# A change to a kernel

A Trainium2 kernel in raw Bass. Each change is traced through the code before it is run; then its result is given, and at the end why.

## The inputs

From the reference program:

~~~python
D_MODEL = 1024
BATCH = 1
SEQ = 2048
DEPTH = 1
CHUNK = 64
RET_HEADS = 4
RET_DK = 128
RET_DV = 128
GDN_HEADS = 4
GDN_DK = 128
GDN_DV = 128
CONV_WIDTH = 4
D_FF = 4 * D_MODEL
ROPE_BASE = 10000.0
NORM_EPS = 1e-6
RET_QK_W = RET_HEADS * RET_DK
RET_W = RET_HEADS * RET_DV
GDN_QK_W = GDN_HEADS * GDN_DK
GDN_W = GDN_HEADS * GDN_DV
MIX_W = RET_W + GDN_W
CONV_CH = 2 * GDN_QK_W + GDN_W
D_IN = 2 * RET_QK_W + 2 * RET_W + 2 * GDN_QK_W + 2 * GDN_W + 2 * GDN_HEADS
N_MOD = 6
kernel_name = "hybrid_retention_gdn_adaln_block"
_drawn_inputs = setup_inputs
def setup_inputs(seed: int = 0) -> dict:
    key = jax.random.key(seed)
    ks = jax.random.split(key, 20)
    f32 = jnp.float32
    nrm = lambda k, shape, s: jax.random.normal(k, shape, f32) * s
    dt = jnp.exp(jax.random.uniform(ks[7], (DEPTH, GDN_HEADS), f32, np.log(1e-3), np.log(1e-1)))
    return {
        "x": nrm(ks[0], (BATCH, SEQ, D_MODEL), 1.0),
        "c": nrm(ks[1], (BATCH, D_MODEL), 1.0),
        "ada_w": nrm(ks[2], (DEPTH, D_MODEL, N_MOD * D_MODEL), 0.5 * D_MODEL ** -0.5),
        "ada_b": nrm(ks[3], (DEPTH, N_MOD * D_MODEL), 0.02),
        "norm_mix_w": 1.0 + nrm(ks[4], (DEPTH, D_MODEL), 0.02),
        "w_in": nrm(ks[5], (DEPTH, D_MODEL, D_IN), D_MODEL ** -0.5),
        "conv_w": nrm(ks[6], (DEPTH, CONV_WIDTH, CONV_CH), CONV_WIDTH ** -0.5),
        "a_log": jnp.log(jax.random.uniform(ks[8], (DEPTH, GDN_HEADS), f32, 1.0, 16.0)),
        "dt_bias": dt + jnp.log(-jnp.expm1(-dt)),
        "ret_norm_w": 1.0 + nrm(ks[9], (DEPTH, RET_W), 0.02),
        "gdn_norm_w": 1.0 + nrm(ks[10], (DEPTH, GDN_DV), 0.02),
        "w_out": nrm(ks[11], (DEPTH, MIX_W, D_MODEL), MIX_W ** -0.5),
        "norm_mlp_w": 1.0 + nrm(ks[12], (DEPTH, D_MODEL), 0.02),
        "w_ff1": nrm(ks[13], (DEPTH, D_MODEL, D_FF), D_MODEL ** -0.5),
        "w_ff2": nrm(ks[14], (DEPTH, D_FF, D_MODEL), D_FF ** -0.5),
        "norm_final_w": 1.0 + nrm(ks[15], (D_MODEL,), 0.02),
    }
def setup_inputs(seed=0):
    import zlib
    import numpy as np
    out = dict(_drawn_inputs(seed))
    spreads = {}
    factors = {'norm_mix_w': 8.0,
     'a_log': 2.884,
     'ret_norm_w': 28.47,
     'gdn_norm_w': 27.304,
     'norm_mlp_w': 21.592,
     'norm_final_w': 7.884}
    for name, (base, spread) in spreads.items():
        noise = np.random.default_rng([zlib.crc32(name.encode()), seed]).standard_normal(out[name].shape)
        drawn = base * np.exp(spread * noise) if base else spread * noise
        out[name] = __import__('jax').numpy.asarray(drawn.astype(out[name].dtype))
    for name, factor in factors.items():
        out[name] = (out[name] * factor).astype(out[name].dtype)
    return out
~~~

## The kernel

This version passes the check below. Parts that the changes do not touch are left out, as marked.

~~~python
from contextlib import ExitStack
import numpy as np
import concourse.bass as bass
from concourse import mybir
ACT = mybir.ActivationFunctionType
ALU = mybir.AluOpType
AX = mybir.AxisListType
F32 = mybir.dt.float32
F32R = mybir.dt.float32r
P = 128
D = 1024
SEQ = 2048
NT = 512
NB = SEQ // NT
KT = D // P
HEADS = 4
# ... lines 17 to 21 left out
DK = 128
TAPS = 4
HIST = TAPS - 1
UNIT = 8
GK, GQ, GV, RK, RQ, RV, RG, GZ = range(UNIT)
FFG = 4
NG = FF // P // FFG
NRAW = 2
HALVES = 4
LEVELS = 7
SLOTS = 64
PAR_MASK = 32
PAR = PAR_MASK + P
(C_RETW, C_GDNW, C_QDEC, C_KDEC, C_SDEC) = range(12, 17)
GSTEPS = 19
RING = 4
PROJ, OUT, FF1, FF2 = range(4)
def dense_plan():
# ... lines 40 to 45 left out
    for n in range(UNITS + 1):
# ... lines 47 to 50 left out
        elif n == UNITS:
            new = [(OUT, b - 1, j, 0) for j in range(KT)]
            one, two = zip(*[ff(b - 1, g) for g in range(NG)])
# ... lines 54 to 58 left out
        elif u == 0:
            o = [(OUT, b - 1, j, 0) for j in range(KT)]
            one, two = ff(b - 1, 0)
            new = p[0:4] + o + p[4:8] + one + two
            per = [3] * SLOTS
        elif u < HEADS - 1:
            new = []
            for g in (2 * u - 1, 2 * u):
                one, two = ff(b - 1, g)
                at = 0 if g % 2 else 4
# ... lines 69 to 84 left out
TILES, WINDOWS = dense_plan()
TILE_AT = {t: g for g, t in enumerate(TILES)}
def steps(n, s):
    first, per = WINDOWS[n]
    at = first + sum(per[:s])
# ... lines 90 to 97 left out
GROUP_OF, TAKEN = [], []
for _tile in TILES:
    GROUP_OF.append(len(TAKEN))
    _kind, _b, _x, _y = _tile
    if _kind == PROJ:
        TAKEN.append(("proj_evac", UNIT * _b + _x + 1))
    elif _kind == OUT:
        TAKEN.append(("out_evac", KT * _b + _x + 1))
    elif _kind == FF1:
        TAKEN.append(("ff1_evac", NG * FFG * _b + FFG * _x + _y + 1))
    else:
        TAKEN.append(("ff2_evac", 2 * NG * FFG * _b + 2 * FFG * _x + 2 * _y + 1))
# ... lines 110 to 115 stand in the diff
RING_AT = {}
for _b in range(NB):
    if _b + 1 < NB:
# ... lines 119 to 123 left out
RING_USES = sorted(RING_AT, key=RING_AT.get)
def ring_free(at):
    kind, b, j = RING_USES[at]
    if kind == "sq":
        return "sq_ready", KT * NORM["h", b] + j + 1
    if kind == "xn":
        return "xn_ready", KT * SPLIT["h", b] + j + 1
    return "ms_lo", (2 * HEADS - 1) * b + j + 1
# ... lines 132 to 140 stand in the diff
front_start conv_steps tanh_k tanh_q tanh_v tanh_rg tanh_gz y_k y_q y_v y_rg y_gz
swap_k swap_q rot_cos_k rot_sin_k rot_cos_q rot_sin_q rot_k rot_q
# ... lines 143 to 146 left out
negc_ready gfac gvar rvar silu_v mod_steps gates_done kd_ready ks_out r_ready tr_out vnew_ready upd_out g_state o2_out
ro_steps rsq rpow ro_t go_steps gsq gpow go_t
mix_r mix_g mix_l mr_kept mg_kept ring0 ring1 ring2 ring3 ms_hi ms_lo
o_ready o_dma0 o_dma1 o_dma2 o_dma3 x1_in x1_lo_in x1_hi_in
""".split()
def build(nc, xT, w_all, w_gate, ada_w, c_col, ada_b, norms, par, masks, cos, sin, gate_par, out):
    ctx = ExitStack()
    with ctx:
        def sb(name, shape, dt=F32):
# ... lines 156 to 163 stand in the diff
        hid = sb("hid", [P, 2, FFG, NT], F32R)
        ffs = sb("ffs", [P, 2, NT])
        ffr = sb("ffr", [P, NT])
        xr = sb("xr", [P, RING, NT])
        late_hidden = nc.sbuf_tensor("hid_late", [P, 2, FFG, NT], F32R)
        hid_late = late_hidden.__enter__()
        late_hidden.__exit__(None, None, None)
        mixing = sb("mixing", [P, 16, NT])
        (yk, sqk, sqq, gs, LT, orr, th, swp,
         yq, yv, knat, kT, vnat, Dm, attn, og) = (mixing[:, i, :] for i in range(16))
        T, U, X, Lm, bD = yk, yv, sqk, sqq, gs
# ... lines 175 to 182 left out
        io = sb("io", [P, 4, NT])
        row1 = sb("row1", [P, NT])
        cs = sb("cs", [P, 2, NT])
        consts = sb("consts", [P, 4, P])
        lmask = sb("lmask", [P, LEVELS, P])
        para = sb("para", [P, HEADS, PAR])
        gb = sb("gb", [P, 2, HEADS, 2 * SUB])
        states = sb("states", [P, 2, HEADS, P])
        hist = sb("hist", [P, HEADS, 3 * HIST])
# ... lines 192 to 197 stand in the diff
        mod = ab[:, 0:48]
        A1, B1, GA, A2, B2, GM, WF = (ab[:, 48 + i * KT:48 + (i + 1) * KT] for i in range(7))
        ccol = ab[:, 104:112]
        adab = ab[:, 112:160]
        nrm = small[:, 0:24]
# ... lines 203 to 213 left out
        scol = small[:, 208:216]
        acc = ctx.enter_context(nc.psum_tensor("acc", [P, 2, 512], F32))
        pm = ctx.enter_context(nc.psum_tensor("pm", [P, 6, 512], F32))
        bA, bB, bC, bD_, bE, bF = (pm[:, i, :] for i in range(6))
# ... lines 218 to 236 left out
        sqrow, dg = row1[:, :], io[:, 2, :]
        gateT = io[:, 3, :]
# ... lines 239 to 251 stand in the diff
            return hid_late if b == NB - 1 and g % 2 else hid
        def ring_in(key):
            at = RING_AT[key]
            return RINGSEM[at % RING], 16 * (at // RING + 1), xr[:, at % RING, :]
        @block.sync
        def _(e):
            e.dma_start(ab[:, 104:112], c_col).then_inc(S["mod_par_in"], 16)
            e.dma_start(ab[:, 112:160], ada_b).then_inc(S["mod_par_in"], 16)
            e.dma_start(nrm, norms).then_inc(S["mod_par_in"], 16)
            e.dma_start(gpar, gate_par).then_inc(S["mod_par_in"], 16)
            e.dma_start(consts[:, :, :], masks[:, 0:4, :]).then_inc(S["const_in"], 16)
            e.dma_start(wg[:, :, :], w_gate).then_inc(S["const_in"], 16)
            def load(g):
# ... lines 265 to 287 stand in the diff
                g, k = divmod(d, KT)
                kind, b, i, y = TILES[g]
                half = k // 4
                local = 2 * g + half
# ... lines 292 to 295 left out
                if kind == FF2:
                    first, last = k % 4 == 0, k % 4 == 3
                    group += half
                if first and group >= 2:
                    name, count = TAKEN[group - 2]
# ... lines 301 to 308 stand in the diff
                        e.wait_ge(S["ms_lo"], (2 * HEADS - 1) * b + k + 1)
                    elif i == 0:
                        e.wait_ge(S["mix_l"], 2 * (b + 1))
# ... lines 312 to 318 stand in the diff
                        e.wait_ge(S["hid_lo"], NG * FFG * b + FFG * i + k + 1)
                bank = acc[:, group % 2, :]
                slot = local % HALVES
                at = k % 4
                whi = w2[:, 0, slot, at * P:(at + 1) * P]
                wlo = w2[:, 1, slot, at * P:(at + 1) * P]
                e.matmul(bank, whi, x[:, 0, :], start=first, stop=False)
                e.matmul(bank, whi, x[:, 1, :], start=False, stop=False)
# ... lines 327 to 329 left out
            def column_sums(n, bank):
                e.wait_ge(S["sq_added"], (KT - 1) * (n + 1))
                for t in range(SUB):
                    m = e.matmul(bank[:, 2 * t:2 * t + 2], sub(sqrow, t), ones[:, 0:2], start=True, stop=True)
                m.then_inc(S["colsum_ready"], 1)
            def row_everywhere(n, bank):
# ... lines 336 to 342 stand in the diff
                    m = e.matmul(bank[0:8, :], wgs[:, 0, k, :], hT[:, 1, k, :], start=False, stop=k == KT - 1)
                m.then_inc(S["gate_rows"], 1)
            def gate_columns(m, bank):
                e.wait_ge(S["gate_copied"], m + 1)
                turn(bank, gateT).then_inc(S["gate_out"], 1)
            def four(bank, lhs, rhs):
# ... lines 349 to 355 left out
            def mix(n, s):
                u = n % HEADS
                if s == 8:
                    e.wait_ge(S["gstrict"], n + 1)
                    for t in range(SUB):
                        m = e.matmul(sub(bA, t), sub(gs, t), upper, start=True, stop=True)
                    m.then_inc(S["d_out"], 1)
                    for j, mask in enumerate((upper, strict, ones)):
                        m = e.matmul(bB[:, 4 * j:4 * j + 4], mask, decay_of(n), start=True, stop=True)
                    m.then_inc(S["gc_out"], 1)
# ... lines 366 to 371 stand in the diff
                        e.wait_ge(S["row_kept"], count)
                    turn(bC, rot[:, 0, :])
                    turn(bD_, pr[:, RV - RK, :]).then_inc(S["rt_out"], 1)
                if s == 11:
# ... lines 376 to 382 left out
                    turn(bB, yv).then_inc(S["gt_out"], 1)
                if s == 13:
                    e.wait_ge(S["rot_q"], n + 1)
                    e.wait_ge(S["d_exp"], n + 1)
                    four(bA, rot[:, 0, :], rot[:, 1, :]).then_inc(S["s_out"], 1)
# ... lines 388 to 396 left out
                if s in (16, 19, 23, 27):
                    t = (16, 19, 23, 27).index(s)
                    e.wait_ge(S["r_state"], SUB * n + t)
                    e.matmul(sub(bC, t), sub(rot[:, 1, :], t), s_ret(n), start=True, stop=True).then_inc(S["r_cross"], 1)
# ... lines 401 to 418 left out
                if 24 <= s <= 44 and s % 4 == 0:
# ... lines 420 to 426 left out
                    if l < LEVELS - 1:
                        four(bB, U, X).then_inc(S["y_out"], 1)
                    else:
                        four(bF, X, U).then_inc(S["y_out"], 1)
                if s == 36:
                    e.wait_ge(S["ro_steps"], 6 * n + 6)
                    turn(bC, orr).then_inc(S["ro_t"], 1)
                if s in range(46, 62, 4):
# ... lines 435 to 438 left out
                    e.matmul(sub(bB, t), sub(kT, t), s_gdn(n), start=True, stop=True).then_inc(S["ks_out"], 1)
# ... lines 440 to 444 left out
                if s in range(49, 65, 4):
                    t = (s - 49) // 4
                    e.wait_ge(S["vnew_ready"], SUB * n + t + 1)
                    if t == 0:
                        e.wait_ge(S["kd_ready"], n + 1)
                        e.wait_ge(S["ro_steps"], 6 * n + 6)
                        if u == 0 and n:
                            e.wait_ge(S["xn_ready"], KT * (SPLIT["m", n // HEADS - 1] + 1))
# ... lines 453 to 455 left out
                    e.matmul(sub(bA, t), sub(attn, t), rv_[:, 1, :], start=True, stop=True).then_inc(S["o2_out"], 1)
            def turned_out(n):
# ... lines 458 to 480 stand in the diff
            for n in range(UNITS + 1):
                b, u = n // HEADS, n % HEADS
                for s in range(SLOTS):
# ... lines 484 to 501 left out
                    if u == 2 and b + 1 < NB:
                        if s == 40:
                            e.wait_ge(S["mix_r"], n + 1)
                            column_sums(NORM["h", b + 1], bC)
                        if s == 43:
                            row_everywhere(NORM["h", b + 1], bC)
                    if u == 3 and b + 1 < NB:
                        if s == 29:
                            e.wait_ge(S["ro_steps"], 6 * n + 2)
# ... lines 511 to 516 stand in the diff
        def _(e):
            def hi(local):
                tile = local // 2
                e.wait_ge(RAWSEM[tile % NRAW], 16 * (tile // NRAW + 1))
                if local >= HALVES:
                    e.wait_ge(S["w_used"], local - HALVES + 1)
                e.activation(w2[:, 0, local % HALVES, :], raw[:, tile % NRAW, local % 2 * NT:(local % 2 + 1) * NT],
                             ACT.Copy).then_inc(S["w_hi"], 1)
            def square(n, j, x):
                kind, b = NORMS[n]
                if j == 0 and n:
                    e.wait_ge(S["colsum_ready"], n)
                    before, at = NORMS[n - 1]
                    if before == "f":
                        e.wait_ge(S["o_ready"], KT * (at + 1))
                    else:
                        e.wait_ge(S["xn_ready"], KT * (SPLIT[before, at] + 1))
# ... lines 534 to 537 left out
                    e.wait_ge(S["sq_added"], (KT - 1) * n + j - 2)
                dst = sqrow if j == 0 else io[:, j % 2, :]
                e.activation(dst, x, ACT.Square).then_inc(S["sq_ready"], 1)
# ... lines 541 to 547 stand in the diff
                e.activation(dst[:, 0, j, :], io[:, 2 + j % 2, :], ACT.Copy).then_inc(S["h_hi"], 1)
            def next_h(b, j):
                if j == 0:
                    e.wait_ge(S["w_used"], used((PROJ, HEADS * b - 1, UNIT - 1, 0)))
                modulated(SPLIT["h", b], hT, A1, B1, j)
# ... lines 553 to 558 stand in the diff
                e.activation(gu, gu, ACT.Exp, scale=-1.0).then_inc(S["gate_exp"], 1)
                e.activation(gbt, gbt, ACT.Exp, scale=-1.0).then_inc(S["gate_exp"], 1)
            def evac(g):
                _, n, i, _ = TILES[g]
# ... lines 563 to 608 left out
            def ring_load(kind, b, j):
                key = (kind, b, j)
                at = RING_AT[key]
                if at >= RING:
                    name, count = ring_free(at - RING)
                    e.wait_ge(S[name], count)
# ... lines 615 to 621 left out
                    e.dma_start(dst, mixed_kept[b, j]).then_inc(sem, 16)
                else:
                    e.dma_start(dst, xT[b, :, j, :]).then_inc(sem, 16)
# ... lines 625 to 630 stand in the diff
            def front(m, s):
                if s == 41:
                    e.wait_ge(S["proj_evac"], UNIT * m + RK + 1)
                    e.wait_ge(S["rot_q"], m)
                    e.wait_ge(S["r_upd"], m)
                    e.activation(swp[0:64, :], pr[64:128, 0, :], ACT.Copy).then_inc(S["swap_k"], 1)
                    e.activation(swp[64:128, :], pr[0:64, 0, :], ACT.Copy).then_inc(S["swap_k"], 1)
                if s == 44:
                    e.wait_ge(S["conv_steps"], 12 * m + 4)
                    e.activation(tanh_at[GV], conv_at[GV], ACT.Tanh, scale=0.5).then_inc(S["tanh_v"], 1)
                if s == 47:
                    e.wait_ge(S["proj_evac"], UNIT * m + RQ + 1)
                    e.wait_ge(S["rot_k"], m + 1)
                    e.activation(swp[0:64, :], pr[64:128, 1, :], ACT.Copy).then_inc(S["swap_q"], 1)
                    e.activation(swp[64:128, :], pr[0:64, 1, :], ACT.Copy).then_inc(S["swap_q"], 1)
                if s == 48:
                    e.wait_ge(S["conv_steps"], 12 * m + 8)
                    e.wait_ge(S["y_out"], (LEVELS - 1) * m)
                    e.activation(tanh_at[GQ], conv_at[GQ], ACT.Tanh, scale=0.5).then_inc(S["tanh_q"], 1)
                if s == 53:
                    e.wait_ge(S["conv_steps"], 12 * m + 12)
                    e.wait_ge(S["mr_kept"], 16 * m)
                    e.activation(tanh_at[GK], conv_at[GK], ACT.Tanh, scale=0.5).then_inc(S["tanh_k"], 1)
            def mix(n, s):
                u = n % HEADS
                if s == 8:
                    e.wait_ge(S["d_out"], n + 1)
                    e.activation(Dm, bA, ACT.Exp).then_inc(S["d_exp"], 1)
# ... lines 659 to 682 left out
                if 22 <= s <= 42 and s % 4 == 2:
                    l = (s - 22) // 4 + 1
                    if l > 1:
                        e.wait_ge(S["y_out"], (LEVELS - 1) * n + l - 1)
                        e.wait_ge(S["t_turned"], (LEVELS - 2) * n + l - 1)
                        e.activation(U, bF, ACT.Copy).then_inc(S["u_turned"], 1)
                    e.wait_ge(S["x_out"], (LEVELS - 1) * n + l)
                    e.activation(X, bE, ACT.Copy).then_inc(S["x_ready"], 1)
# ... lines 691 to 693 left out
                if s == 38:
                    e.wait_ge(S["mix_r"], n + 1)
                    e.dma_start(mixed_kept[n // HEADS, u], ymix).then_inc(S["mr_kept"], 16)
                if s in range(47, 63, 4):
# ... lines 698 to 701 left out
                    e.activation(rv_[:, 1, :], sub(bE, t), ACT.Copy,
                                 scale=beta_of(n)[:, t:t + 1]).then_inc(S["vnew_ready"], 1)
# ... lines 704 to 707 left out
            e.activation(scol, ccol, ACT.Exp, scale=-1.0).then_inc(S["silu_c"], 1)
            e.activation(negA, gpar[:, 0:4], ACT.Exp).then_inc(S["silu_c"], 1)
            e.wait_ge(S["const_in"], 32)
            e.activation(wgs[:, 0, :, :], wg[:, :, :], ACT.Copy).then_inc(S["wg_split"], 1)
# ... lines 712 to 733 stand in the diff
                    for d in steps(n, s):
                        dense(d)
# ... lines 736 to 741 left out
                    if u == 0 and b >= 2 and s in (7, 8, 9):
                        for j in {7: (0, 1, 2, 3), 8: (4, 5), 9: (6, 7)}[s]:
                            e.wait_ge(S["o_ready"], KT * (b - 2) + j + 1)
                            e.dma_start(out[b - 2, :, j, :], io[:, j % 4, :]).then_inc(OSEM[j % 4], 16)
                            if j == 3:
                                e.dma_start(x1[:, 0:4, :], xT[b - 1, :, 0:4, :]).then_inc(S["x1_lo_in"], 16)
                            if j == 7:
                                e.dma_start(x1[:, 4:8, :], xT[b - 1, :, 4:8, :]).then_inc(S["x1_hi_in"], 16)
# ... lines 750 to 752 left out
                    if u == 2 and b + 1 < NB:
# ... lines 754 to 756 left out
                        if 10 <= s < 10 + 3 * KT and (s - 10) % 3 == 0:
                            j = (s - 10) // 3
                            sem, count, x = ring_in(("sq", b + 1, j))
                            e.wait_ge(sem, count)
# ... lines 761 to 773 left out
                    if u == 3:
                        if s == 0 and b + 1 < NB:
# ... lines 776 to 781 left out
                            e.dma_start(cs[:, 0, :], cos[b + 1]).then_inc(S["cs_in"], 16)
                            e.dma_start(cs[:, 1, :], sin[b + 1]).then_inc(S["cs_in"], 16)
                        if b and b + 1 < NB and s < 4:
# ... lines 785 to 790 stand in the diff
                            mixed_high(b, s - 54)
                        if 57 <= s < 60:
# ... lines 793 to 795 left out
            for j in range(KT):
                e.wait_ge(S["o_ready"], KT * (NB - 1) + j + 1)
                e.dma_start(out[NB - 1, :, j, :], io[:, j % 4, :]).then_inc(OSEM[j % 4], 16)
# ... lines 799 to 801 left out
        def _(e):
            one = 1.0
            def scaled_sums(n, bank):
                e.wait_ge(S["colsum_ready"], n + 1)
                e.tensor_scalar(ms, bank[:, 0:2 * SUB:2], 1.0 / D, EPS, ALU.mult, ALU.add).then_inc(S["ms_ready"], 1)
# ... lines 807 to 809 left out
            def add_square(n, j):
# ... lines 811 to 813 left out
                e.tensor_tensor(sqrow, sqrow, io[:, j % 2, :], ALU.add).then_inc(S["sq_added"], 1)
            def normed(hn, row, j, x):
                if j >= 2:
                    e.wait_ge(S["hf_ready"], KT * hn + j - 1)
                e.tensor_tensor(io[:, j % 2, :], x, row, ALU.mult).then_inc(S["xn_ready"], 1)
            def next_normed(b, j):
                if j == 0:
                    e.wait_ge(S["row_kept"], KEPT["h", b])
                sem, count, x = ring_in(("xn", b, j))
# ... lines 823 to 892 left out
            def front(m, s):
                u = m % HEADS
                if s == 39:
                    e.wait_ge(S["proj_evac"], UNIT * m + 3)
                    e.wait_ge(S["conv_steps"], 12 * m)
                    h3 = hist[:, u, :].rearrange("p (a c) -> p a c", a=3)
                    e.tensor_scalar(pg[:, :, 0:HIST], h3, one, None, ALU.mult).then_inc(S["front_start"], 1)
                    e.wait_ge(S["front_start"], 2 * m + 1)
                    e.tensor_scalar(h3, pg[:, :, NT:NT + HIST], one, None, ALU.mult).then_inc(S["front_start"], 1)
                    e.wait_ge(S["front_start"], 2 * m + 2)
                    conv(m, 0, GV, (0, 1))
                if s == 41:
                    conv(m, 0, GV, (2, 3))
                if s == 42:
                    e.wait_ge(S["lvl_mask"], (LEVELS - 1) * m)
                    conv(m, 1, GQ, (0, 1))
                if s == 43:
                    conv(m, 1, GQ, (2, 3))
                    e.wait_ge(S["cs_in"], 32 + 32 * (m // HEADS))
                if s == 45:
                    rotate(m, 0, S["swap_k"], S["rot_sin_k"], S["rot_cos_k"], S["rot_k"])
                if s == 47:
                    e.wait_ge(S["x_out"], (LEVELS - 1) * m)
                    conv(m, 2, GK, (0, 1))
                if s == 51:
                    conv(m, 2, GK, (2, 3))
                if s == 52:
                    rotate(m, 1, S["swap_q"], S["rot_sin_q"], S["rot_cos_q"], S["rot_q"])
                if s == 55:
                    twice_silu(S["tanh_k"], m, yk, tanh_at[GK], conv_at[GK], S["y_k"])
# ... lines 923 to 1056 left out
            def dense(d):
# ... lines 1058 to 1079 left out
                if kind == FF2 and k % 4 == 3:
# ... lines 1081 to 1087 left out
                    e.scalar_tensor_tensor(out=x1[:, o, :], in0=acc[:, (GROUP_OF[g] + k // 4) % 2, :],
                                           scalar=GM[:, o:o + 1], in1=x1[:, o, :], op0=ALU.mult,
                                           op1=ALU.add).then_inc(S["ff2_evac"], 1)
                    if i == NG - 1 and o >= 2:
                        add_square(NORM["f", b], o - 1)
            e.memset(mhalf, -0.5).then_inc(S["host_consts"], 1)
            e.memset(states[:, :, :, :], 0.0).then_inc(S["host_consts"], 1)
            e.memset(hist[:, :, :], 0.0).then_inc(S["host_consts"], 1)
            e.wait_ge(S["silu_c"], 2)
            e.wait_ge(S["mod_par_in"], 64)
            e.tensor_scalar(negA, negA, -1.0, None, ALU.mult).then_inc(S["silu_v"], 1)
            e.tensor_scalar(scol, scol, one, None, ALU.add).then_inc(S["silu_v"], 1)
# ... lines 1100 to 1130 stand in the diff
            scaled_sums(0, bB)
# ... lines 1132 to 1155 stand in the diff
            e.wait_ge(S["lmask_in"], 16)
            twice_silu(S["tanh_q"], 0, yq, tanh_at[GQ], conv_at[GQ], S["y_q"])
            twice_silu(S["tanh_v"], 0, yv, tanh_at[GV], conv_at[GV], S["y_v"])
            for n in range(UNITS + 1):
                b, u = n // HEADS, n % HEADS
                for s in range(SLOTS):
# ... lines 1162 to 1180 left out
                    if u == 0 and b >= 2 and s in (8, 9):
                        for j in (4, 5) if s == 8 else (6, 7):
# ... lines 1183 to 1188 stand in the diff
                            add_square(m, KT - 1)
                        if s == 34:
# ... lines 1191 to 1213 left out
                    if u == 3 and b + 1 < NB:
                        if b == 0 and s == 0:
                            for j in range(2, KT):
# ... lines 1217 to 1222 stand in the diff
                            gates(b + 1, 2 * (s - 31), bD_)
                            gates(b + 1, 2 * (s - 31) + 1, bD_)
            f = NORM["f", NB - 1]
            add_square(f, KT - 1)
            scaled_sums(f, bC)
            diagonal(f)
            keep_row(f, bC)
# ... lines 1230 to 1232 left out
        def _(e):
            def lo(local):
                tile = local // 2
                e.wait_ge(S["w_hi"], local + 1)
                e.tensor_tensor(w2[:, 1, local % HALVES, :], raw[:, tile % NRAW, local % 2 * NT:(local % 2 + 1) * NT],
                                w2[:, 0, local % HALVES, :].bitcast(F32), ALU.subtract).then_inc(S["w_lo"], 1)
# ... lines 1239 to 1241 left out
            def low_part(hn, dst, j):
                e.wait_ge(S["h_hi"], KT * hn + j + 1)
                e.tensor_tensor(dst[:, 1, j, :], io[:, 2 + j % 2, :], dst[:, 0, j, :].bitcast(F32),
                                ALU.subtract).then_inc(S["h_lo"], 1)
            def hidden_low(b, g, i):
                e.wait_ge(S["hid_hi"], NG * FFG * b + FFG * g + i + 1)
                e.tensor_tensor(hidden(b, g)[:, 1, i, :], ffs[:, i % 2, :], hidden(b, g)[:, 0, i, :].bitcast(F32),
                                ALU.subtract).then_inc(S["hid_lo"], 1)
# ... lines 1250 to 1259 left out
            def front(m, s):
                if s == 40:
                    e.wait_ge(S["r_cross"], SUB * m)
                    e.wait_ge(S["proj_evac"], UNIT * m + RK + 1)
                    e.wait_ge(S["cs_in"], 32 + 32 * (m // HEADS))
                    e.tensor_tensor(rot[:, 0, :], pr[:, 0, :], cs[:, 0, :], ALU.mult).then_inc(S["rot_cos_k"], 1)
                if s == 42:
                    e.wait_ge(S["proj_evac"], UNIT * m + RQ + 1)
                    e.tensor_tensor(rot[:, 1, :], pr[:, 1, :], cs[:, 0, :], ALU.mult).then_inc(S["rot_cos_q"], 1)
                if s == 57:
                    e.wait_ge(S["gates_done"], m // HEADS + 1)
                    e.wait_ge(S["lt_ready"], m)
                    e.tensor_tensor(by_sub(gs), over_subs(strict), over_tokens(decay_of(m)), ALU.mult).then_inc(S["gstrict"], 1)
            def mix(n, s):
# ... lines 1274 to 1285 left out
                if 18 <= s <= 38 and s % 4 == 2:
# ... lines 1287 to 1289 left out
                    else:
                        e.wait_ge(S["x_out"], (LEVELS - 1) * n + l - 1)
                    e.tensor_tensor(by_sub(Lm), by_sub(LT), over_subs(lmask[:, l, :]), ALU.mult).then_inc(S["lvl_mask"], 1)
# ... lines 1293 to 1303 left out
            e.wait_ge(S["lmask_in"], 16)
            e.wait_ge(S["host_consts"], 3)
# ... lines 1306 to 1319 stand in the diff
                    for d in steps(n, s):
                        dense(d)
# ... lines 1322 to 1351 left out
def constants():
    r = np.arange(P)
    f = np.float32
    masks = np.zeros((P, 4 + LEVELS, P), f)
# ... lines 1356 to 1365 left out
    cos, sin = np.cos(ang).T, np.sin(ang).T
    cos = np.concatenate([cos, cos]).astype(f).reshape(P, NB, NT).transpose(1, 0, 2)
    sin = np.concatenate([-sin, sin]).astype(f).reshape(P, NB, NT).transpose(1, 0, 2)
    par = np.zeros((P, HEADS, PAR), f)
    s, c = r[:, None], r[None, :]
    for h in range(HEADS):
        lg = np.log(1.0 - 2.0 ** (-5.0 - h))
        scale = DK ** -0.5
# ... lines 1374 to 1379 left out
def layout(x, c, ada_w, ada_b, norm_mix_w, w_in, conv_w, a_log, dt_bias, ret_norm_w, gdn_norm_w, w_out,
           norm_mlp_w, w_ff1, w_ff2, norm_final_w):
    masks, cos, sin, par = constants()
    def cols(v):
# ... lines 1384 to 1389 left out
    for u in range(HEADS):
        for i in range(UNIT):
            at = first[i] + u * P
# ... lines 1393 to 1395 left out
    for g in range(NG):
        for i in range(FFG):
            at = (g * FFG + i) * P
            stream.append(tile(w1[:, at:at + P]))
        rows = w2[g * FFG * P:(g + 1) * FFG * P].reshape(FFG, P, KT, P)
        for i in range(FFG):
            part = rows[:, :, 2 * i:2 * i + 2, :]
# ... lines 1403 to 1405 left out
        for slot, which in ((GK, 1), (GQ, 0), (GV, 2)):
# ... lines 1407 to 1438 left out
~~~

## The check

Each version is built for the chip and then run in the instruction-level simulator with its race detector on. The run must end, and the outputs must be finite and agree with the reference within bounds. A version can fail by a data race, a semaphore race, a deadlock, NaN or inf, wrong values, a read of memory that it has not written, or a refusal by the build. The simulator fills memory that was never written with NaN and refuses most reads of bytes that still belong to an earlier tile. The race detector takes semaphore waits and drains, with what follows from them, as order. Queue order serves between TensorE's matmuls and transposes, except in the row-tile case below; on another engine it does not order a compute instruction's write after an earlier compute instruction's read, whatever the distance. It also counts as data races, when nothing orders them, two engines on one PSUM bank and 32-partition quadrant, reads included; two matmuls from different row tiles of one tiling mode into one bank and quadrant; and two Pool instructions in which different Q7 cores both read or both write the same 16 partitions, the cores being counted from each operand's start partition. A wait on an engine's compute instruction covers its earlier compute instructions. Most reads of SBUF or PSUM bytes last written under another tensor's name are refused, padding included.

## Change 1, to the kernel above

~~~diff
--- before.py
+++ after.py
@@ -110,6 +110,8 @@
         TAKEN.append(("ff2_evac", 2 * NG * FFG * _b + 2 * FFG * _x + 2 * _y + 2))
 NORMS = [("h", 0), ("h", 1), ("m", 0), ("h", 2), ("f", 0), ("m", 1), ("h", 3), ("f", 1), ("m", 2), ("f", 2), ("m", 3),
          ("f", 3)]
+LATE_ADA = 2 * KT
+ADA_SLOTS = (6, 10, 21, 25, 29, 33, 37, 41)
 NORM = {x: i for i, x in enumerate(NORMS)}
 SPLIT = {x: i for i, x in enumerate(x for x in NORMS if x[0] != "f")}
 KEPT = {x: i + 1 for i, x in enumerate(x for x in NORMS[1:] if x[0] != "m")}
@@ -132,9 +134,9 @@
 SEMAPHORES = """
 const_in lmask_in cs_in par_in mod_par_in host_consts
 raw0 raw1 w_hi w_lo w_used
-ada0 ada1 ada2 ada3 silu_c ada_sums mod_cols mod_ready
+ada0 ada1 ada2 ada3 late0 late1 late2 late3 silu_c ada_parts ada_sums mod_used mod_cols mod_ready
 sq_ready sq_added colsum_ready ms_ready rstd_ready diag_ready row_ready row_kept xn_ready
-hf_ready h_hi h_lo
+hf_ready h_hi h_lo h0_even h0_odd
 first_mask t_turned u_turned nq_ready
 wg_split gate_rows gate_copied gate_out gate_steps gate_exp
 proj_evac out_evac ff1_relu ff1_evac hid_hi hid_lo ff2_evac
@@ -156,8 +158,11 @@
             return ctx.enter_context(nc.sbuf_tensor(name, shape, dt))
         S = {n: ctx.enter_context(nc.semaphore(n)) for n in SEMAPHORES}
         mixed_kept = nc.dram_tensor("mixed_kept", (NB, 2 * HEADS, P, NT), F32, kind="Internal").ap()
+        late_ada = nc.sbuf_tensor("ada_late", [P, 4, 4 * NT], F32)
+        ada_late = late_ada.__enter__()
+        late_ada.__exit__(None, None, None)
+        mT = sb("mT", [P, 2, KT, NT], F32R)
         hT = sb("hT", [P, 2, KT, NT], F32R)
-        mT = sb("mT", [P, 2, KT, NT], F32R)
         w2 = sb("w2", [P, 2, HALVES, 4 * P], F32R)
         raw = sb("raw", [P, NRAW, KT * P])
         x1 = sb("x1", [P, KT, NT])
@@ -192,6 +197,7 @@
         rv_ = sb("rvv", [P, 2, P])
         small = sb("small", [P, 256])
         ab = sb("ab", [P, 48 + 7 * KT + 8 + 48])
+        silu2 = sb("silu2", [P, KT, 2])
         wg = sb("wg", [P, KT, 8])
         wgs = sb("wgs", [P, 2, KT, 8], F32R)
         ident, ones, upper, strict = (consts[:, i, :] for i in range(4))
@@ -239,13 +245,20 @@
         RAWSEM = (S["raw0"], S["raw1"])
         RINGSEM = (S["ring0"], S["ring1"], S["ring2"], S["ring3"])
         ADASEM = (S["ada0"], S["ada1"], S["ada2"], S["ada3"])
-        ada_at = [k % 4 for k in range(KT)] + [k % 3 for k in range(2 * KT)]
-        ada_turn = [ada_at[:k].count(ada_at[k]) for k in range(3 * KT)]
+        LATESEM = (S["late0"], S["late1"], S["late2"], S["late3"])
         OSEM = (S["o_dma0"], S["o_dma1"], S["o_dma2"], S["o_dma3"])
         def ada_slot(k):
-            at = 4 * ada_at[k]
-            return mixing[:, at:at + 4, :].rearrange("p a n -> p (a n)")
-        ada_acc = [x.rearrange("p a n -> p (a n)") for x in (io[:, :, :], x1[:, 0:4, :], x1[:, 4:8, :])]
+            if k < KT:
+                return mixing[:, 4 * (k % 4):4 * (k % 4) + 4, :].rearrange("p a n -> p (a n)")
+            return ada_late[:, k % 4, :]
+        def ada_in(k):
+            if k < KT:
+                return ADASEM[k % 4], 16 * (k // 4 + 1)
+            return LATESEM[k % 4], 16 * ((k - KT) // 4 + 1)
+        def ada_acc(g):
+            return x1[:, 4 * (g - 1):4 * g, :].rearrange("p a n -> p (a n)")
+        def split_count(hn, j):
+            return KT * (hn - 1) + j + 1
         def used(tile):
             return 2 * TILE_AT[tile] + 2
         def hidden(b, g):
@@ -265,23 +278,30 @@
                 if g >= NRAW:
                     e.wait_ge(S["w_lo"], 2 * (g - NRAW) + 2)
                 e.dma_start(raw[:, g % NRAW, :], w_all[weight_index(TILES[g])]).then_inc(RAWSEM[g % NRAW], 16)
-            for k in range(3 * KT):
-                if ada_turn[k]:
-                    before = max(j for j in range(k) if ada_at[j] == ada_at[k])
-                    e.wait_ge(S["ada_sums"], before + 1)
-                e.dma_start(ada_slot(k), ada_w[k // KT, k % KT]).then_inc(ADASEM[ada_at[k]], 16)
-                if k == 3:
-                    load(0)
-                    load(1)
-                    e.dma_start(x1[:, :, :], xT[0]).then_inc(S["x1_in"], 16)
-                    e.dma_start(lmask[:, :, :], masks[:, 4:4 + LEVELS, :]).then_inc(S["lmask_in"], 16)
-                    e.dma_start(para[:, :, :], par).then_inc(S["par_in"], 16)
-                    e.dma_start(cs[:, 0, :], cos[0]).then_inc(S["cs_in"], 16)
-                    e.dma_start(cs[:, 1, :], sin[0]).then_inc(S["cs_in"], 16)
-                if k in (10, 13, 16, 19):
-                    load(2 + (k - 10) // 3)
-            for g in range(6, len(TILES)):
+            def ada_load(k):
+                e.dma_start(ada_slot(k), ada_w[k // KT, k % KT]).then_inc(ada_in(k)[0], 16)
+            ada_load(0)
+            ada_load(1)
+            e.dma_start(x1[:, :, :], xT[0]).then_inc(S["x1_in"], 16)
+            ada_load(2)
+            ada_load(3)
+            load(0)
+            load(1)
+            for k in range(4, KT):
+                e.wait_ge(S["mod_used"], k - 3)
+                ada_load(k)
+            e.dma_start(para[:, :, :], par).then_inc(S["par_in"], 16)
+            e.dma_start(lmask[:, :, :], masks[:, 4:4 + LEVELS, :]).then_inc(S["lmask_in"], 16)
+            e.dma_start(cs[:, 0, :], cos[0]).then_inc(S["cs_in"], 16)
+            e.dma_start(cs[:, 1, :], sin[0]).then_inc(S["cs_in"], 16)
+            for k in range(KT, KT + 4):
+                ada_load(k)
+            for g in range(NRAW, len(TILES)):
                 load(g)
+                window, i = divmod(g - UNIT - 6, UNIT)
+                if 0 <= window < 3 and i < 4:
+                    e.wait_ge(S["ada_sums"], 4 * window + i + 1)
+                    ada_load(KT + 4 + 4 * window + i)
         @block.tensor
         def _(e):
             def dense(d):
@@ -301,8 +321,10 @@
                     e.wait_ge(S[name], count)
                 if kind == PROJ:
                     x = hT[:, :, k, :]
-                    if i == 0 and b % HEADS == 0:
-                        e.wait_ge(S["h_lo"], KT * SPLIT["h", b // HEADS] + k + 1)
+                    if i == 0 and b == 0:
+                        e.wait_ge(S["h0_odd"] if k % 2 else S["h0_even"], k // 2 + 1)
+                    elif i == 0 and b % HEADS == 0:
+                        e.wait_ge(S["h_lo"], split_count(SPLIT["h", b // HEADS], k))
                 elif kind == OUT:
                     x = mT[:, :, k, :]
                     if i == 0 and k < KT - 1:
@@ -312,7 +334,7 @@
                 elif kind == FF1:
                     x = mT[:, :, k, :]
                     if i == 0 and y == 0:
-                        e.wait_ge(S["h_lo"], KT * SPLIT["m", b] + k + 1)
+                        e.wait_ge(S["h_lo"], split_count(SPLIT["m", b], k))
                 else:
                     x = hidden(b, i)[:, :, k % 4, :]
                     if y == 0 and half == 0:
@@ -336,7 +358,8 @@
                 e.wait_ge(S["diag_ready"], n + 1)
                 e.matmul(bank, ones, dg, start=True, stop=True).then_inc(S["row_ready"], 1)
             def gate_rows(b, bank):
-                e.wait_ge(S["h_lo"], KT * (SPLIT["h", b] + 1))
+                if b:
+                    e.wait_ge(S["h_lo"], split_count(SPLIT["h", b], KT - 1))
                 for k in range(KT):
                     e.matmul(bank[0:8, :], wgs[:, 0, k, :], hT[:, 0, k, :], start=k == 0, stop=False)
                     e.matmul(bank[0:8, :], wgs[:, 1, k, :], hT[:, 0, k, :], start=False, stop=False)
@@ -366,6 +389,8 @@
                 if s == 9:
                     e.wait_ge(S["rot_k"], n + 1)
                     e.wait_ge(S["mix_r"], n)
+                    if n == HEADS:
+                        e.wait_ge(S["mod_steps"], 4)
                     kept = [KEPT[x] for x in (("h", n // HEADS + 1),) if u == 3 and x in KEPT]
                     kept += [KEPT[x] for x in (("f", n // HEADS - 2),) if u == 0 and x in KEPT]
                     for count in kept:
@@ -458,23 +483,32 @@
                 e.wait_ge(S["go_steps"], 6 * n + 6)
                 turn(bE, og).then_inc(S["go_t"], 1)
             def mod_columns(g, bank):
-                e.wait_ge(S["ada_sums"], KT * (g + 1))
+                e.wait_ge(S["ada_sums"], KT * g)
                 for j in range(16):
-                    m = e.matmul(bank[:, 2 * (16 * g + j):2 * (16 * g + j) + 2], ada_acc[g][:, j * P:(j + 1) * P],
-                                 ones[:, 0:2], start=True, stop=True)
+                    at = 2 * (16 * g + j)
+                    m = e.matmul(bank[:, at:at + 2], ada_acc(g)[:, j * P:(j + 1) * P], ones[:, 0:2], start=True, stop=True)
                 m.then_inc(S["mod_cols"], 1)
+            def mod_direct(k, bank):
+                e.wait_ge(*ada_in(k))
+                for j in range(16):
+                    at = 2 * (16 * k + j)
+                    m = e.matmul(bank[:, at:at + 2], ada_slot(k)[:, j * P:(j + 1) * P], silu2[:, k, :], start=True, stop=True)
+                m.then_inc(S["mod_used"], 1)
             e.wait_ge(S["const_in"], 32)
-            mod_columns(0, bC)
-            column_sums(0, bB)
-            row_everywhere(0, bA)
-            e.wait_ge(S["wg_split"], 2)
-            gate_rows(0, bF)
-            gate_columns(0, bF)
+            e.wait_ge(S["silu_v"], 4)
+            for k in range(KT):
+                mod_direct(k, bC)
+                if k == 5:
+                    column_sums(0, bB)
+                if k == 6:
+                    row_everywhere(0, bA)
             for d in range(UNIT * KT):
                 dense(d)
-            mod_columns(1, bC)
-            mod_columns(2, bC)
-            e.wait_ge(S["mod_ready"], 2)
+                if d == KT - 1:
+                    e.wait_ge(S["wg_split"], 2)
+                    gate_rows(0, bF)
+                if d == 2 * KT - 1:
+                    gate_columns(0, bF)
             e.wait_ge(S["par_in"], 16)
             e.wait_ge(S["lmask_in"], 16)
             e.wait_ge(S["host_consts"], 3)
@@ -511,6 +545,11 @@
                             gate_rows(b + 1, bD_)
                         if s == 31:
                             gate_columns(b + 1, bD_)
+                        if b == 0 and s == 42:
+                            e.wait_ge(S["mix_r"], n + 1)
+                            mod_columns(1, bC)
+                        if b == 0 and s == 44:
+                            mod_columns(2, bC)
             column_sums(NORM["f", NB - 1], bC)
             row_everywhere(NORM["f", NB - 1], bC)
         @block.scalar
@@ -541,7 +580,7 @@
             def modulated(hn, dst, A, B, j):
                 e.wait_ge(S["xn_ready"], KT * hn + j + 1)
                 if j >= 2:
-                    e.wait_ge(S["h_lo"], KT * hn + j - 1)
+                    e.wait_ge(S["h_lo"], split_count(hn, j - 2))
                 e.activation(io[:, 2 + j % 2, :], io[:, j % 2, :], ACT.Identity, scale=A[:, j:j + 1],
                              bias=B[:, j:j + 1]).then_inc(S["hf_ready"], 1)
                 e.wait_ge(S["hf_ready"], KT * hn + j + 1)
@@ -553,6 +592,8 @@
             def h_for_mlp(b, j):
                 if j == 0:
                     e.wait_ge(S["w_used"], used((OUT, b, KT - 1, 0)))
+                if j == 0 and b == 0:
+                    e.wait_ge(S["mod_ready"], 2)
                 modulated(SPLIT["m", b], mT, A2, B2, j)
             def gate_exps(m):
                 e.wait_ge(S["gate_steps"], GSTEPS * m + 3)
@@ -625,6 +666,8 @@
             def mixed_high(b, j):
                 if j == 0 and b:
                     e.wait_ge(S["w_used"], used((FF1, b - 1, NG - 1, FFG - 1)))
+                elif j == 0:
+                    e.wait_ge(S["ada_sums"], LATE_ADA)
                 sem, count, x = ring_in(("mix", b, j))
                 e.wait_ge(sem, count)
                 e.activation(mT[:, 0, j, :], x, ACT.Copy).then_inc(S["ms_hi"], 1)
@@ -712,22 +755,21 @@
             for h in range(3):
                 hi(h)
             e.wait_ge(S["x1_in"], 16)
-            e.wait_ge(S["mod_cols"], 1)
             for j in range(KT):
                 square(0, j, x1[:, j, :])
             e.wait_ge(S["mod_ready"], 1)
             for j in range(KT):
-                modulated(0, hT, A1, B1, j)
+                e.wait_ge(S["xn_ready"], j + 1)
+                e.activation(hT[:, 0, j, :], x1[:, j, :], ACT.Identity, scale=A1[:, j:j + 1],
+                             bias=B1[:, j:j + 1]).then_inc(S["h_hi"], 1)
             for i in range(UNIT):
                 hi(2 * i + 3)
                 hi(2 * i + 4)
                 evac(i)
-                if i == 0:
+                if i == 1:
                     gate_exps(0)
-            e.wait_ge(S["mod_cols"], 3)
-            e.dma_start(x1[:, :, :], xT[0]).then_inc(S["x1_in"], 16)
-            for s in range(SLOTS):
-                front(0, s)
+                for s in {3: range(47), 5: range(47, SLOTS)}.get(i, ()):
+                    front(0, s)
             for n in range(UNITS + 1):
                 b, u = n // HEADS, n % HEADS
                 for s in range(SLOTS):
@@ -785,6 +827,9 @@
                             next_h(b + 1, 4 + s)
                         if s == 33 and b + 1 < NB:
                             gate_exps(b + 1)
+                        if b == 0 and s == 50:
+                            e.wait_ge(S["mod_cols"], 2)
+                            e.dma_start(x1[:, :, :], xT[0]).then_inc(S["x1_in"], 16)
                         if 44 <= s < 48:
                             ring_load("mix", b, s - 44)
                         if 54 <= s < 58:
@@ -1100,31 +1145,42 @@
             e.wait_ge(S["silu_v"], 2)
             e.reciprocal(scol, scol).then_inc(S["silu_v"], 1)
             e.wait_ge(S["silu_v"], 3)
-            e.tensor_tensor(scol, scol, ccol, ALU.mult).then_inc(S["silu_v"], 1)
+            e.tensor_tensor(silu2[:, :, :], scol.unsqueeze(2).to_broadcast([P, KT, 2]),
+                            ccol.unsqueeze(2).to_broadcast([P, KT, 2]), ALU.mult).then_inc(S["silu_v"], 1)
+            def ada_sum(part):
+                k, half = divmod(part, 2)
+                g, j = 1 + k // KT, k % KT
+                cols = slice(half * 2 * NT, (half + 1) * 2 * NT)
+                if half == 0:
+                    e.wait_ge(*ada_in(KT + k))
+                acc_half = ada_acc(g)[:, cols]
+                piece = ada_slot(KT + k)[:, cols]
+                if j == 0:
+                    ins = e.tensor_scalar(acc_half, piece, silu2[:, j, 0:1], None, ALU.mult)
+                else:
+                    e.wait_ge(S["ada_parts"], part - 1)
+                    ins = e.scalar_tensor_tensor(out=acc_half, in0=piece, scalar=silu2[:, j, 0:1], in1=acc_half,
+                                                 op0=ALU.mult, op1=ALU.add)
+                ins.then_inc(S["ada_parts"], 1)
+                if half:
+                    e.wait_ge(S["ada_parts"], part + 1)
+                    e.sem_inc(S["ada_sums"], 1)
+            def late_mods():
+                e.wait_ge(S["mod_cols"], 2)
+                e.tensor_tensor(mod[:, 16:48], bC[:, 32:96:2], adab[:, 16:48], ALU.add).then_inc(S["mod_steps"], 1)
+                e.wait_ge(S["mod_steps"], 4)
+                e.tensor_copy(GA, mod[:, 16:24]).then_inc(S["mod_steps"], 1)
+                e.tensor_copy(B2, mod[:, 24:32]).then_inc(S["mod_steps"], 1)
+                e.tensor_copy(GM, mod[:, 40:48]).then_inc(S["mod_steps"], 1)
+                e.tensor_copy(WF, nrm[:, 16:24]).then_inc(S["mod_steps"], 1)
+                e.scalar_tensor_tensor(out=A2, in0=mod[:, 32:40], scalar=one, in1=nrm[:, 8:16], op0=ALU.add,
+                                       op1=ALU.mult).then_inc(S["mod_steps"], 1)
+                e.wait_ge(S["mod_steps"], 9)
+                e.sem_inc(S["mod_ready"], 1)
+            e.wait_ge(S["host_consts"], 3)
             e.wait_ge(S["silu_v"], 4)
-            def ada_sum(g):
-                for j in range(KT):
-                    k = KT * g + j
-                    e.wait_ge(ADASEM[ada_at[k]], 16 * (ada_turn[k] + 1))
-                    if j == 0:
-                        ins = e.tensor_scalar(ada_acc[g], ada_slot(k), scol[:, 0:1], None, ALU.mult)
-                    else:
-                        e.wait_ge(S["ada_sums"], k)
-                        ins = e.scalar_tensor_tensor(out=ada_acc[g], in0=ada_slot(k), scalar=scol[:, j:j + 1],
-                                                     in1=ada_acc[g], op0=ALU.mult, op1=ALU.add)
-                    ins.then_inc(S["ada_sums"], 1)
-            ada_sum(0)
-            e.wait_ge(S["mod_cols"], 1)
-            e.tensor_tensor(mod[:, 0:16], bC[:, 0:32:2], adab[:, 0:16], ALU.add).then_inc(S["mod_steps"], 1)
-            e.wait_ge(S["mod_steps"], 1)
-            e.tensor_copy(B1, mod[:, 0:8]).then_inc(S["mod_steps"], 1)
-            e.scalar_tensor_tensor(out=A1, in0=mod[:, 8:16], scalar=one, in1=nrm[:, 0:8], op0=ALU.add,
-                                   op1=ALU.mult).then_inc(S["mod_steps"], 1)
-            e.wait_ge(S["mod_steps"], 3)
-            e.wait_ge(S["host_consts"], 3)
             e.wait_ge(S["wg_split"], 1)
             e.tensor_tensor(wgs[:, 1, :, :], wg[:, :, :], wgs[:, 0, :, :].bitcast(F32), ALU.subtract).then_inc(S["wg_split"], 1)
-            e.sem_inc(S["mod_ready"], 1)
             e.wait_ge(S["x1_in"], 16)
             for j in range(1, KT):
                 add_square(0, j)
@@ -1132,24 +1188,33 @@
             diagonal(0)
             e.wait_ge(S["row_ready"], 1)
             for j in range(KT):
-                normed(0, bA, j, x1[:, j, :])
+                e.tensor_tensor(x1[:, j, :], x1[:, j, :], bA, ALU.mult).then_inc(S["xn_ready"], 1)
+            e.wait_ge(S["mod_used"], KT)
+            parts = bC[:, 0:NT // 2].rearrange("p (k j two) -> p j k two", j=16, two=2)[:, :, :, 0]
+            e.tensor_reduce(mod[:, 0:16], parts, AX.X, ALU.add).then_inc(S["silu_v"], 1)
+            e.wait_ge(S["silu_v"], 5)
+            e.tensor_tensor(mod[:, 0:16], mod[:, 0:16], adab[:, 0:16], ALU.add).then_inc(S["mod_steps"], 1)
+            e.wait_ge(S["mod_steps"], 1)
+            e.tensor_copy(B1, mod[:, 0:8]).then_inc(S["mod_steps"], 1)
+            e.scalar_tensor_tensor(out=A1, in0=mod[:, 8:16], scalar=one, in1=nrm[:, 0:8], op0=ALU.add,
+                                   op1=ALU.mult).then_inc(S["mod_steps"], 1)
+            e.wait_ge(S["mod_steps"], 3)
+            e.sem_inc(S["mod_ready"], 1)
             e.wait_ge(S["xn_ready"], KT)
+            for j in range(KT):
+                if j >= 4:
+                    e.wait_ge(S["h0_odd"] if j % 2 else S["h0_even"], j // 2 - 1)
+                e.tensor_scalar(io[:, j % 4, :], x1[:, j, :], A1[:, j:j + 1], B1[:, j:j + 1], ALU.mult,
+                                ALU.add).then_inc(S["hf_ready"], 1)
+                if j % 2:
+                    e.wait_ge(S["h_hi"], j + 1)
+                    e.wait_ge(S["hf_ready"], j + 1)
+                    e.tensor_tensor(hT[:, 1, j, :], io[:, j % 4, :], hT[:, 0, j, :].bitcast(F32),
+                                    ALU.subtract).then_inc(S["h0_odd"], 1)
+            e.wait_ge(S["h0_odd"], KT // 2)
             gates_copy(0, bF)
             for k in range(GSTEPS + 1):
                 gates(0, k, bF)
-            ada_sum(1)
-            ada_sum(2)
-            e.wait_ge(S["mod_cols"], 3)
-            e.tensor_tensor(mod[:, 16:48], bC[:, 32:96:2], adab[:, 16:48], ALU.add).then_inc(S["mod_steps"], 1)
-            e.wait_ge(S["mod_steps"], 4)
-            e.tensor_copy(GA, mod[:, 16:24]).then_inc(S["mod_steps"], 1)
-            e.tensor_copy(B2, mod[:, 24:32]).then_inc(S["mod_steps"], 1)
-            e.tensor_copy(GM, mod[:, 40:48]).then_inc(S["mod_steps"], 1)
-            e.tensor_copy(WF, nrm[:, 16:24]).then_inc(S["mod_steps"], 1)
-            e.scalar_tensor_tensor(out=A2, in0=mod[:, 32:40], scalar=one, in1=nrm[:, 8:16], op0=ALU.add,
-                                   op1=ALU.mult).then_inc(S["mod_steps"], 1)
-            e.wait_ge(S["mod_steps"], 9)
-            e.sem_inc(S["mod_ready"], 1)
             e.wait_ge(S["par_in"], 16)
             for s in range(SLOTS):
                 front(0, s)
@@ -1183,6 +1248,8 @@
                             out_tile(b - 2, j)
                     if n + 1 < UNITS:
                         front(n + 1, s)
+                    if b == 0 and s in ADA_SLOTS:
+                        ada_sum(len(ADA_SLOTS) * n + ADA_SLOTS.index(s))
                     if u == 0 and b >= 1:
                         m = NORM["m", b - 1]
                         if s == 33:
@@ -1217,6 +1284,8 @@
                                 next_normed(b + 1, j)
                         if b and s < 4:
                             next_normed(b + 1, 4 + s)
+                        if b == 0 and s == SLOTS - 1:
+                            late_mods()
                         if s == 30:
                             gates_copy(b + 1, bD_)
                         if 31 <= s <= 40:
@@ -1306,14 +1375,16 @@
             for h in range(3):
                 lo(h)
             rms_power(0)
-            for j in range(KT):
-                low_part(0, hT, j)
+            for j in range(0, KT, 2):
+                e.wait_ge(S["h_hi"], j + 1)
+                e.wait_ge(S["hf_ready"], j + 1)
+                e.tensor_tensor(hT[:, 1, j, :], io[:, j % 4, :], hT[:, 0, j, :].bitcast(F32),
+                                ALU.subtract).then_inc(S["h0_even"], 1)
             for i in range(UNIT):
                 lo(2 * i + 3)
                 lo(2 * i + 4)
-            e.wait_ge(S["mod_ready"], 2)
-            for s in range(SLOTS):
-                front(0, s)
+                for s in {5: range(42), 6: range(42, 57), 7: range(57, SLOTS)}.get(i, ()):
+                    front(0, s)
             for n in range(UNITS + 1):
                 b, u = n // HEADS, n % HEADS
                 for s in range(SLOTS):
~~~

### Trace

1. Hunks in order.
- New constants `LATE_ADA`=16 and `ADA_SLOTS` (8 slots).
- Semaphores late0-3, ada_parts, mod_used, h0_even and h0_odd.
- `ada_late` is allocated and released, `mT` moves onto its bytes, and `silu2` is added.
- `ada_slot`, `ada_in`, `ada_acc` and `split_count` are redefined.
- Sync loads are reordered, with late loads placed among the weight loads.
- PE: h0_even/h0_odd and renumbered h_lo waits, a `mod_steps` wait at n=4, `mod_direct` into bC, gates moved inside the projection, and `mod_columns` at n=3.
- ACT: direct high split from x1, `front(0)` interleaved with evacuations, and the x1 reload at n=3 slot 50.
- DVE: split sums, in-place normalisation, odd low parts, `late_mods`.
- Pool: even low parts, interleaved `front(0)`.

2. Overlay. `ada_late` is 4·2048·4 = 32768 B; `mT` is 2·8·512·4 = 32768 B, allocated right after the release. Could mT writes hit live weights? `mixed_high(0,0)` waits `ada_sums` >= 16, the full count of 16 late pieces, and each count follows `e.wait_ge(S["ada_parts"], part + 1)`. Both half reads are complete by then. Pool's low plane follows ms_hi. PE reads mT only after those writes. Closed. Net growth is `silu2`, 64 B.

3. Early modulation. Slots 0-3 are loaded; k=4 waits `mod_used` >= 1 and k=7 waits >= 4. The ADASEM counts are 16 and then 32, and the second load of each follows consumption of the first. Outputs are at columns 2(16k+j): k=0 gives 0..31 and k=7 gives 224..255. The reduction over `(k j two)` with the last index 0 takes 8 partial sums for each of 16 columns. `silu2` is written before silu_v=4, which PE waits for. DVE reads bC after mod_used=8, so no bank overlap occurs. One PSUM input and fp32 throughout are legal.

4. Can `column_sums` at k=5 block the loads? Sync needs only mod_used=4 to finish its early list. The squares need x1_in, issued after two ada loads. Pool may need lmask first, issued after mod_used=4, before PE can stop at k=5. No cycle.

5. Normalisation in place. DVE overwrites x1[j] after its sq_ready waits and the column sum. ACT reads x1[j] after xn_ready j+1 and mod_ready. DVE fills io[j%4]; io[2] held dg, whose PE read is covered by row_ready. At j=4 it waits h0_even >= 1, at j=5 h0_odd >= 1, at j=6 h0_even >= 2, at j=7 h0_odd >= 2: each is the earlier reader of that quarter. Pool reads even j after h_hi and hf_ready j+1. PE k=6 waits even=4 and k=7 waits odd=4, so `gate_rows(0)` after d=7 sees all of hT. `gates_copy` writes io[3] after h0_odd=4. Closed.

6. Counts. h_lo now starts with SPLIT index 1: `split_count(1,0)`=1, as Pool's first `low_part` gives. hf_ready has 8 increments from DVE and later ones from ACT, which follow xn_ready above 8, itself after DVE waited for hf_ready=8. No wait can be met by a mixture. Left-out lines with old h_lo counts cannot be checked.

7. Prologue deadlock? ACT after evac(3) enters slots 0-46: swap_k needs proj_evac=4, present; tanh_v needs conv_steps=4. DVE reaches that after the gates. Their exponentials run at i=1, after PE's `gate_columns` at d=15, and evac(2) has supplied proj_evac=3. After evac(5), ACT slot 47 needs rot_k. DVE slot 45 needs Pool slot 40, run after lo(14); hi(14) is already issued. Could ACT slot 53 need Pool slot 42, which waits for hi(16)? conv_steps=12 comes from DVE slot 51, before rotate q at slot 52. ACT then proceeds to hi(15), hi(16), and Pool follows. No cycle.

8. Removed `mod_ready` >= 2 waits on PE and Pool. Mixing's early weights are read by PE `mod_direct`. Pool's and ACT's first mixing writes follow proj_evac, which follows later PE work. PE's first mix write to bA/bB waits gstrict, after gates_done, which DVE issues after its bA, bB and bC reads. Closed by these chains.

9. Late loads. k=8..11 go to fresh slots. After load(14), sync waits ada_sums=1 and loads k=12 into slot 0, last used by piece 0. The middle window g=22 waits 5 for k=16; the last, g=33, waits 12 for k=23. DVE gives count 1 at n=0 s=10, 2 at s=25, 3 at s=33, 4 at s=41. Could the stream starve DVE? The per-slot plan of these windows is left out. With eight projection tiles per unit, load(16) needs count 2, load(17) count 3 and load(18) count 4, while tile 16 belongs to n=1. Piece 4 at n=1 needs only load(14) and count 1. The later windows repeat by 8 tiles and 4 counts. No cycle shows.

10. Late sums. Parts 0 and 1 overwrite x1[:,0:4]: ACT's reads are covered by h_hi=8 and DVE's own by hf_ready=8, both waited at j=7. Part 16 starts x1[:,4:8] likewise. Part p waits ada_parts >= p-1, which covers part p-2 on the same half. Part 31 runs at n=3 s=41 and yields ada_sums=16.

11. PE at n=3 s=42 waits mix_r=4, so the retention readers of bC are through. It writes columns 32..63, then 64..95 at s=44 after counts 8 and 16. DVE reads `bC[:, 32:96:2]` at s=63 after mod_cols=2. The next printed bC write, n=4 s=9, waits mod_steps=4, which is exactly that read: steps 1-3 were early. ACT's x1 reload waits mod_cols=2, so PE's reads are done. A2/B2 reach ACT behind mod_ready=2. GA, GM and WF are used by DVE after its wait for 9. The left-out out-tile evacuation must wait x1_in=32; its line is not visible, but the reload was already a second increment before the change.

12. Weighed: the riskiest new access is mT over `ada_late`, closed by `e.wait_ge(S["ada_sums"], LATE_ADA)`; next is bC at n=3, closed by the mix_r and mod_steps waits. Residual risk lies in left-out h_lo or x1_in waits and the window plan. The forecast is a pass.

Verdict before the run: it passes the check (chance of passing: 84 in 100).

### Result

The version passed the check. It also gave the right result on a Trainium2 chip.

## Why change 1 passed

A near version failed with a semaphore race:

~~~text
SemaphoreRace: SP (I-77) increments semaphore 111:ada0 from 32 to 48 and is not ordered after PE (I-1006)'s wait for it >= 32, which can be met by SP (I-66) (incremented it to 32) and also by this update: on hardware the wait may pass after either.
~~~

From that version to this one (the hunks that bear on the fault; one other is left out):

~~~diff
--- before.py
+++ after.py
@@ -135,5 +135,5 @@
 const_in lmask_in cs_in par_in mod_par_in host_consts
 raw0 raw1 w_hi w_lo w_used
-ada0 ada1 ada2 ada3 silu_c ada_parts ada_sums mod_used mod_cols mod_ready
+ada0 ada1 ada2 ada3 late0 late1 late2 late3 silu_c ada_parts ada_sums mod_used mod_cols mod_ready
 sq_ready sq_added colsum_ready ms_ready rstd_ready diag_ready row_ready row_kept xn_ready
 hf_ready h_hi h_lo h0_even h0_odd
@@ -246,4 +246,5 @@
         RINGSEM = (S["ring0"], S["ring1"], S["ring2"], S["ring3"])
         ADASEM = (S["ada0"], S["ada1"], S["ada2"], S["ada3"])
+        LATESEM = (S["late0"], S["late1"], S["late2"], S["late3"])
         OSEM = (S["o_dma0"], S["o_dma1"], S["o_dma2"], S["o_dma3"])
         def ada_slot(k):
@@ -251,4 +252,8 @@
                 return mixing[:, 4 * (k % 4):4 * (k % 4) + 4, :].rearrange("p a n -> p (a n)")
             return ada_late[:, k % 4, :]
+        def ada_in(k):
+            if k < KT:
+                return ADASEM[k % 4], 16 * (k // 4 + 1)
+            return LATESEM[k % 4], 16 * ((k - KT) // 4 + 1)
         def ada_acc(g):
             return x1[:, 4 * (g - 1):4 * g, :].rearrange("p a n -> p (a n)")
@@ -275,5 +280,5 @@
                 e.dma_start(raw[:, g % NRAW, :], w_all[weight_index(TILES[g])]).then_inc(RAWSEM[g % NRAW], 16)
             def ada_load(k):
-                e.dma_start(ada_slot(k), ada_w[k // KT, k % KT]).then_inc(ADASEM[k % 4], 16)
+                e.dma_start(ada_slot(k), ada_w[k // KT, k % KT]).then_inc(ada_in(k)[0], 16)
             ada_load(0)
             ada_load(1)
@@ -485,8 +490,8 @@
                 m.then_inc(S["mod_cols"], 1)
             def mod_direct(k, bank):
-                e.wait_ge(ADASEM[k % 4], 16 * (k // 4 + 1))
+                e.wait_ge(*ada_in(k))
                 for j in range(16):
-                    m = e.matmul(bank[:, 2 * j:2 * j + 2], ada_slot(k)[:, j * P:(j + 1) * P], silu2[:, k, :],
-                                 start=k == 0 and j == 0, stop=k == KT - 1)
+                    at = 2 * (16 * k + j)
+                    m = e.matmul(bank[:, at:at + 2], ada_slot(k)[:, j * P:(j + 1) * P], silu2[:, k, :], start=True, stop=True)
                 m.then_inc(S["mod_used"], 1)
             e.wait_ge(S["const_in"], 32)
@@ -1148,5 +1153,5 @@
                 cols = slice(half * 2 * NT, (half + 1) * 2 * NT)
                 if half == 0:
-                    e.wait_ge(ADASEM[k % 4], 16 * ((KT + k) // 4 + 1))
+                    e.wait_ge(*ada_in(KT + k))
                 acc_half = ada_acc(g)[:, cols]
                 piece = ada_slot(KT + k)[:, cols]
~~~

The easiest place to break is the hand-over from early to late weight pieces. Sync runs `e.wait_ge(S["mod_used"], k - 3)` only for k=4..7, so it has seen at most `mod_used`=4. It then issues k=8..11 with no further wait, while PE may not have passed its waits for k=4..7.

In the near version `ADASEM[k % 4]` served every piece. On `ada0`, k=0 brings 16, k=4 brings 32 (SP I-66) and k=8 brings 48 (SP I-77). By these counts the PE wait for 32, I-1006, is the one in `mod_direct(4)`. `mod_used` >= 5 would show that it had passed, and nothing before k=8 asks for that or for a later PE increment. The message names the missing order after the wait, and sync does not wait for the increment of k=4 either: an increment ordered neither after a wait that it could meet nor after the increments that the wait counted is a race.

Here `return LATESEM[k % 4], 16 * ((k - KT) // 4 + 1)` sends k=8 to `late0`, so `ada0` ends at 32. Each later reuse is ordered: k=12 follows `ada_sums` >= 1, which DVE raises after its wait for `late0` >= 16. The bytes were already safe, since `ada_late` is separate from `mixing`. The Trainium skill's page on DMA bandwidth and descriptors warns of the same hazard on silicon: two DMAs in flight on one semaphore can fill each other's count.

The trace in hindsight. The forecast was right. Steps 2, 10 and 11 closed the byte and bank risks: `ada_sums` >= 16 before `mT`, `mod_steps` >= 4 before the next printed bC write. The trace missed this: step 3 counted `ADASEM` to 16 and 32, and step 9 sent k=8..11 to fresh slots, but neither asked whether PE's waits for k=4..7 had passed when those loads went out, nor named the separate late semaphores as the protection. Steps 6, 9 and 11 leaned on left-out `h_lo` counts, the window plan and the `x1_in` wait. The pass settles those doubts for the simulator, and the chip gave the right result in its run.

To carry over. When a change issues a later batch of DMAs earlier into fresh buffers, check each semaphore as well as the bytes: for every earlier wait on it that the next increment could meet in place of one that the wait counts, the wait must be known to have passed, or the increments that it counts to have landed, before the next increment is issued, or the batch needs semaphores of its own.
